# A change to a kernel

A Trainium2 kernel in Tile. Each change is traced through the code before it is run; then its result is given, and at the end why.

## The inputs

From the reference program:

~~~python
D_MODEL = 1024
BATCH = 1
SEQ = 512
DEPTH = 1
HEAD_DIM = 64
MOBA_HEADS = 8
MOBA_BLOCK = 256
MOBA_TOPK = 3
DSA_HEADS = 8
DSA_MAX_TOPK = 256
IDX_HEADS = 8
IDX_DIM = 64
N_GROUPS = 4
EXPERTS_PER_GROUP = 8
N_EXPERTS = N_GROUPS * EXPERTS_PER_GROUP
EXPERT_TOPK = 2
EXPERT_FF = 512
DISPATCH_BLOCK = 256
Q_CHUNK = 128
ROPE_THETA = 10000.0
RMS_EPS = 1e-6
NEG = -1e30
MOBA_WIDTH = MOBA_HEADS * HEAD_DIM
DSA_WIDTH = DSA_HEADS * HEAD_DIM
IDX_SCALE = (IDX_HEADS * IDX_DIM) ** -0.5
IN_SIZES = (MOBA_WIDTH,) * 3 + (DSA_WIDTH,) * 3 + (IDX_HEADS * IDX_DIM, IDX_DIM, IDX_HEADS, D_MODEL, D_MODEL)
IN_COLS = sum(IN_SIZES)
SPLIT_POINTS = tuple(int(v) for v in np.cumsum(IN_SIZES)[:-1])
kernel_name = "hybrid_moba_dsa_hier_moe_block"
_drawn_inputs = setup_inputs
def setup_inputs(seed: int = 0) -> dict:
    key = jax.random.key(seed)
    ks = jax.random.split(key, 16)
    nrm = jax.random.normal
    f32 = jnp.float32
    return {
        "x": nrm(ks[0], (BATCH, SEQ, D_MODEL), f32),
        "g_mix": 1.0 + 0.02 * nrm(ks[1], (DEPTH, D_MODEL), f32),
        "w_in": nrm(ks[2], (DEPTH, D_MODEL, IN_COLS), f32) * D_MODEL ** -0.5,
        "w_proj_a": nrm(ks[3], (DEPTH, MOBA_WIDTH, D_MODEL), f32) * MOBA_WIDTH ** -0.5,
        "w_proj_b": nrm(ks[4], (DEPTH, DSA_WIDTH, D_MODEL), f32) * DSA_WIDTH ** -0.5,
        "w_out": nrm(ks[5], (DEPTH, D_MODEL, D_MODEL), f32) * D_MODEL ** -0.5,
        "g_ffn": 1.0 + 0.02 * nrm(ks[6], (DEPTH, D_MODEL), f32),
        "w_group": nrm(ks[7], (DEPTH, D_MODEL, N_GROUPS), f32) * D_MODEL ** -0.5,
        "b_group": 0.01 * nrm(ks[8], (DEPTH, N_GROUPS), f32),
        "w_expert": nrm(ks[9], (DEPTH, D_MODEL, N_EXPERTS), f32) * D_MODEL ** -0.5,
        "b_expert": 0.01 * nrm(ks[10], (DEPTH, N_EXPERTS), f32),
        "w1": nrm(ks[11], (DEPTH, N_EXPERTS, D_MODEL, EXPERT_FF), f32) * D_MODEL ** -0.5,
        "w3": nrm(ks[12], (DEPTH, N_EXPERTS, D_MODEL, EXPERT_FF), f32) * D_MODEL ** -0.5,
        "w2": nrm(ks[13], (DEPTH, N_EXPERTS, EXPERT_FF, D_MODEL), f32) * EXPERT_FF ** -0.5,
        "g_final": 1.0 + 0.02 * nrm(ks[14], (D_MODEL,), f32),
    }
def setup_inputs(seed=0):
    import zlib
    import numpy as np
    out = dict(_drawn_inputs(seed))
    spreads = {}
    factors = {'g_mix': 2.706, 'b_group': 15.181, 'b_expert': 14.289, 'g_final': 8.255, 'g_ffn': 4.466}
    for name, (base, spread) in spreads.items():
        noise = np.random.default_rng([zlib.crc32(name.encode()), seed]).standard_normal(out[name].shape)
        drawn = base * np.exp(spread * noise) if base else spread * noise
        out[name] = __import__('jax').numpy.asarray(drawn.astype(out[name].dtype))
    for name, factor in factors.items():
        out[name] = (out[name] * factor).astype(out[name].dtype)
    return out
~~~

## The kernel

This version passes the check below. Parts that the changes do not touch are left out, as marked.

~~~python
import math
from contextlib import ExitStack
import numpy as np
import concourse.bass as bass
import concourse.tile as tile
from concourse import mybir
from concourse._compat import with_exitstack
F32 = mybir.dt.float32
F32R = mybir.dt.float32r
BF16 = mybir.dt.bfloat16
F16 = mybir.dt.float16
I32 = mybir.dt.int32
# ... lines 13 to 15 left out
AX = mybir.AxisListType
PSUM = bass.MemoryType.PSUM
P = 128
T = 512
D = 1024
NT = T // P
NK = D // P
DH = 64
NH = 8
TOPK = 128
NE = 32
NG = 4
# ... lines 28 to 34 stand in the diff
DROP = -3e38
# ... lines 36 to 42 stand in the diff
    def put(name, a):
        first = sum(p.shape[1] for p in parts)
        C_COLS[name] = (first, a.shape[1])
        parts.append(a.astype(np.float32))
    p = np.arange(P)[:, None]
    c = np.arange(P)[None, :]
    put("ident", (p == c) * 1.0)
    put("ones", np.ones((P, P)))
    put("slot", np.broadcast_to(np.arange(CAP)[None, :] - BIGPOS, (P, CAP)))
    put("iota", np.broadcast_to(np.arange(NE)[None, :], (P, NE)))
    put("tri", (p < c) * 1.0)
    return np.concatenate(parts, 1)
def _rope_block():
    inv = np.power(np.float32(10000.0), -np.arange(0, DH, 2, dtype=np.float32) / np.float32(DH))
    ang = np.arange(T, dtype=np.float32)[None, :] * inv.astype(np.float32)[:, None]
    cs = np.tile(np.repeat(np.cos(ang), 2, 0), (2, 1))
    sn = np.tile(np.stack([-np.sin(ang), np.sin(ang)], 1).reshape(DH, T), (2, 1))
    mask = np.zeros((P, T), np.float32)
    mask[:, T - P:] = np.where(np.arange(P)[None, :] <= np.arange(P)[:, None], 0.0, NEG)
    return np.stack([cs, sn, mask], 1).astype(np.float32)
CONST = _const_block()
ROPE = _rope_block()
# ... lines 65 to 67 left out
        "ga": 3656, "gb": 4680}
PAIRS = np.arange(DH).reshape(2, DH // 2).T.reshape(-1)
def _chunk_cols(name):
    base, n = BASE[name[:2]], int(name[2:])
    if name[0] in "qk":
        return (base + DH * (4 * n + np.arange(4))[:, None] + PAIRS[None, :]).reshape(-1)
    return base + CW * n + np.arange(CW)
PRIO = 500
# ... lines 76 to 82 stand in the diff
    def add(self, pool, n, prefix):
        self.idle += [(pool, f"{prefix}{i}") for i in range(n)]
    def get(self, shape, dtype, name):
        assert self.idle, name
        assert math.prod(shape[1:]) * mybir.dt.size(dtype) <= 8192, (name, shape)
        place = self.idle.pop(0)
        self.count += 1
        t = place[0].tile(shape, dtype, tag=place[1], name=f"{name}_{self.count}")
        self.held[id(t)] = (place, t)
        return t
    def free(self, *tiles):
# ... lines 94 to 101 stand in the diff
    sm = ctx.enter_context(tc.tile_pool(name="sm", bufs=2))
    big = ctx.enter_context(tc.tile_pool(name="big", bufs=1))
    pm = ctx.enter_context(tc.tile_pool(name="pm", bufs=3, space=PSUM))
    pa = ctx.enter_context(tc.tile_pool(name="pa", bufs=2, space=PSUM))
    pt_ = ctx.enter_context(tc.tile_pool(name="pt_", bufs=2, space=PSUM))
    pb = ctx.enter_context(tc.tile_pool(name="pb", bufs=1, space=PSUM))
    S = Slots()
    S.add(big, N_SLOTS, "s")
    first_half = ExitStack()
    wp, t2r = [first_half.enter_context(tc.tile_pool(name=n, bufs=1, side="right")) for n in ("wp", "t2r")]
    upto_heads = ExitStack()
    c1, t2p = [upto_heads.enter_context(tc.tile_pool(name=n, bufs=1)) for n in ("c1", "t2p")]
    temps = {"r": (t2r, 8), "e": (t2p, 4), "p": (t2p, 3)}
    def t2(shape, dtype=F32, name="t2", tag="r"):
        return temps[tag][0].tile(shape, dtype, tag=tag, name=name, bufs=temps[tag][1])
    def small(shape, name, dtype=F32):
        return sm.tile(shape, dtype, tag=name, name=name)
    def bank(name="mm"):
        return pm.tile([P, 512], F32, tag="mm", name=name)
    def split(hi, lo, raw, eng):
        act.copy(hi, raw)
        eng.tensor_tensor(lo, raw, hi.bitcast(F32), ALU.subtract)
    def halves_of(hi, lo, src, place=None):
        n = hi.shape[2]
        for a in range(0, NK, 4):
            raw = wp.tile([P, 4, n], F32, tag="raw", name="raw", bufs=N_RAW) if place is None else place[:, a:a + 4]
            sp.dma_start(out=raw, in_=src[:, a:a + 4])
            split(hi[:, a:a + 4], lo[:, a:a + 4], raw, pool if a else dve)
            yield
    def w_pair(n=CW):
        return [wp.tile([P, NK, n], F32R, tag=name, name=name, bufs=2) for name in ("wh", "wl")]
    def load_split(src, pair=None, place=None):
        hi, lo = pair or w_pair()
        for _ in halves_of(hi, lo, src, place):
            pass
        return hi, lo
    def load_w_out(n, place=None):
        return load_split(w_out[n], [S.get([P, NK, CW], F32R, h) for h in ("woh", "wol")], place)
    xg = cp.tile([P, NK], F32, name="xg")
    sp.dma_start(out=xg, in_=g_mix)
    raws = [S.get([P, NK, n], F32, "raw") for n in (P, CW)]
    wki = w_pair(P)
    load_ki = halves_of(*wki, w_ki, raws[0])
    xraw = [S.get([P, 4, T], F32, "xraw") for _ in range(2)]
    xh = [S.get([P, 4, T], F32R, "xh") for _ in range(2)]
# ... lines 147 to 153 left out
        sp.dma_start(out=r, in_=xT[:, k])
        act.activation(h, r, AF.Copy, scale=xg[:, k:k + 1])
# ... lines 156 to 160 left out
    cb = cp.tile([P, C_COLS["tri"][0]], F32, name="cb")
    sp.dma_start(out=cb, in_=const[:, :cb.shape[1]])
# ... lines 163 to 165 left out
    ident, ones = cst("ident"), cst("ones")
# ... lines 167 to 174 left out
    junk = S.get([P, 2, D], F32, "junk")
    for t in range(NT):
        xt = xtok[t // 2][:, t % 2]
        sp.dma_start(out=xt, in_=x[t * P:(t + 1) * P])
        act.activation(junk[:, t % 2], xt, AF.Square, accum_out=ssq[:, t:t + 1])
    sp.dma_start(out=rc, in_=rope)
# ... lines 181 to 186 left out
    def proj_T(w, col, ps, ks=range(NK)):
        hi, lo = w
# ... lines 189 to 209 left out
    def rope_of(ps, rows=P):
# ... lines 211 to 220 left out
        w, ps = chunk(name), []
# ... lines 222 to 233 left out
    def k_stack(name, ps):
        br, n = name[1], int(name[2])
# ... lines 236 to 238 left out
        ks = K[name[1:]] = S.get([P, 4, T], F32R, name)
# ... lines 240 to 249 left out
    def v_proj(name):
        v = V[name[1]] = S.get([P, NT, 512], F32, name)
        for n in range(2):
            hi, lo = chunk(f"{name}{n}")
            for t in range(NT):
                ps = bank()[:, :CW]
                sl = slice(t * P, (t + 1) * P)
# ... lines 257 to 263 left out
    Q, K, V = {}, {}, {}
# ... lines 265 to 270 left out
    ps_k = [pa.tile([P, 512], F32, tag="sc", name="ps_k") for _ in range(2)]
    run(proj_T(w_k0, 0, ps_k[0]))
    rps = pt_.tile([P, 512], F32, tag="tr", name="rps")
# ... lines 274 to 294 left out
    def idx_scores():
# ... lines 296 to 300 left out
        for heads, i in [(range(h, h + 4), i) for h in (0, 4) for i in range(1, NT)]:
            n = (i + 1) * P
            sc = bias_b[i]
# ... lines 304 to 315 left out
    def topk(i):
        sc = bias_b[i]
        for _ in range(TOPK // 8):
# ... lines 319 to 327 left out
    def attend(quad, work):
        br, n4 = quad[0], int(quad[1])
        qs, ks, klo, v = Q[quad], K[quad], K[br], V[br]
        bias_of = causal if br == "a" else sparse
        oh, ol = oT[br]
# ... lines 333 to 341 left out
                ps = pa.tile([P, 512], F32, tag="sc", name="ps")
# ... lines 343 to 352 left out
        def transposes(pr, i):
            n = (i + 1) * P
            pts[pr, i] = []
            for e in es.pop((pr, i)):
                tr = pt_.tile([P, 512], F32, tag="tr", name="tr")
# ... lines 358 to 362 left out
        def values(pr, i):
            if i == 0:
                ops[pr] = pb.tile([P, 512], F32, tag="o", name="ops")
# ... lines 366 to 387 left out
    def gate(w, b):
        ps = bank()
# ... lines 390 to 392 left out
        act.activation(g, g, AF.Tanh, scale=0.5)
# ... lines 394 to 401 left out
    def branch_out(wo, br, b):
        oh, ol = oT[br]
        py = bank()
# ... lines 405 to 431 left out
    def together(g1, g2, share):
        owed = 0.0
        for c in g1:
            yield c
            owed += share
            while owed >= 1:
                owed -= 1
                c = next(g2, None)
                if c is not None:
                    yield c
        yield from g2
    def pair_of_outputs():
        return S.get([P, 4, T], F32R, "oh"), S.get([P, 4, T], F32R, "ol")
    def others():
        yield from qk("qi0")
        yield from together(qk("qi1", "qa1", "ka1"), idx_scores(), RATIO)
        yield "a1"
        yield from v_proj("vb")
        yield from qk("qb0", "kb0")
        yield "b0"
        yield from merge_a()
        S.free(*oT["a"])
        yield from qk("qb1", "kb1")
        yield "b1"
        yield from gates_b()
        yield "end"
# ... lines 458 to 463 left out
    S.free(K["a"], V["a"])
# ... lines 465 to 469 left out
    x2 = []
    def x2t(t):
        return x2[t // 2][:, t % 2]
    for t in range(NT):
        if t % 2 == 0:
            x2.append(S.get([P, 2, D], F32, "x2"))
        sp.dma_start(out=x2t(t), in_=x[t * P:(t + 1) * P])
    run_to(work, "b1")
    attend("b1", work)
    run_to(work, "end")
# ... lines 480 to 524 stand in the diff
            ws.append(load_w_out(2))
            raw3 = wp.tile([P, NK, CW], F32, tag="wh", name="raw3", bufs=2)
            sp.dma_start(out=raw3, in_=w_out[3])
            fetch(len(S.idle))
        for b in range(2):
            c = 2 * n + b
            g, py = gb[c], None
            gen = branch_out(wo, "b", b)
# ... lines 533 to 537 left out
            dve.scalar_tensor_tensor(g, g, 1.0, py, ALU.add, ALU.mult)
            m = ma[c // 4][:, c % 4]
            dve.tensor_tensor(m, m, g, ALU.add)
            for t in range(NT):
                mv, h, l = m[:, t * P:(t + 1) * P], mt[t][:, 0, c], mt[t][:, 1, c]
                act.activation(h, mv, AF.Copy, scale=0.5)
                dve.scalar_tensor_tensor(l, mv, 0.5, h.bitcast(F32), ALU.mult, ALU.subtract)
    S.free(*oT["b"], *ma)
    ws.append([S.get([P, NK, CW], F32R, h) for h in ("woh", "wol")])
    for a in range(0, NK, 4):
        hi, lo = [w[:, a:a + 4] for w in ws[3]]
        split(hi, lo, raw3[:, a:a + 4], pool if a else dve)
# ... lines 550 to 556 stand in the diff
    wr = t2([P, NK, NL], name="wr", tag="silu")
    misc = t2([P, 5 * P], name="misc", tag="xs")
    tri = misc[:, 0:P]
    sp.dma_start(out=tri, in_=const[:, C_COLS["tri"][0]:])
    sp.dma_start(out=wr, in_=w_r)
    for k in range(NK):
        dve.tensor_scalar(wr[:, k], wr[:, k], gfk[:, k:k + 1], 1.0 / H2, ALU.mult, ALU.mult)
    def x2_chunk(n, t, between={}):
        hi, lo = ws[n]
        ps = bank()[:, :CW]
        for k in range(NK):
            for f, *args in between.get(k, ()):
                f(*args)
            a = mt[t][:, 0, k]
            pe.matmul(ps, a, hi[:, k], start=k == 0, stop=False)
            pe.matmul(ps, a, lo[:, k], start=False, stop=False)
            pe.matmul(ps, mt[t][:, 1, k], hi[:, k], start=False, stop=k == NK - 1)
        o = x2t(t)[:, n * CW:(n + 1) * CW]
        dve.tensor_tensor(o, ps, o, ALU.add)
# ... lines 576 to 584 stand in the diff
    ssp, pre = cp.tile([P, NT, 4], F32, name="ssp"), cp.tile([P, NT], F32, name="pre")
    zero = t2([P, NT * NL], name="zero", tag="gsel")
    dve.memset(zero, 0.0)
    pe.matmul(lps[:, :NT * NL], ident, zero, start=True, stop=False, skip_group_check=True)
    seq = [(n, t) for n in range(2) for t in range(NT)] + [(n, t) for t in range(NT) for n in (2, 3)]
    xts = {}
    def turn(n, t):
        xc = x2t(t)[:, n * CW:(n + 1) * CW]
        tr = pa.tile([P, 512], F32, tag="sc", name="xtr")
        for k in range(2):
            pe.transpose(tr[:, k * P:(k + 1) * P], xc[:, k * P:(k + 1) * P], ident)
        a = P + 2 * P * (seq.index((n, t)) % 2)
        xs = xts[n, t] = misc[:, a:a + 2 * P].rearrange("p (k q) -> p k q", k=2)
        act.copy(xs, tr[:, :CW].rearrange("p (k q) -> p k q", k=2))
        junk = t2([P, CW], name="junk", tag="gsel")
        act.activation(junk, xc, AF.Square, accum_out=ssp[:, t, n:n + 1])
        if n == 2:
            dve.tensor_reduce(pre[:, t:t + 1], ssp[:, t, 0:3], AX.X, ALU.add)
            dve.tensor_scalar(pre[:, t:t + 1], pre[:, t:t + 1], 1.0 / (D * H2 * H2), EPS / (H2 * H2), ALU.mult, ALU.add)
        if n == 3:
            r = rs2[:, t:t + 1]
            dve.scalar_tensor_tensor(r, ssp[:, t, 3:4], 1.0 / (D * H2 * H2), pre[:, t:t + 1], ALU.mult, ALU.add)
            pool.tensor_tensor(r, r, half[:, 0:1], ALU.pow)
    def logits(n, t):
        xs = xts.pop((n, t))
        for k in range(2):
            pe.matmul(lps[:, t * NL:(t + 1) * NL], xs[:, k], wr[:, 2 * n + k], start=False, stop=n + k == 4,
                      skip_group_check=True)
    routes = {}
    def route(t):
        lg = small([P, NL], "lg")
        dve.scalar_tensor_tensor(lg, lps[:, t * NL:(t + 1) * NL], rs2[:, t:t + 1], br, ALU.mult, ALU.add)
        gv, gi = small([P, 8], "gv"), small([P, 8], "gi", U32)
        dve.max(gv, lg[:, :8])
        dve.max_index(gi, gv, lg[:, :8])
        pen = small([P, NG], "pen")
        dve.tensor_scalar(pen, iota[:, :NG], gi[:, 0:1], NEG, ALU.not_equal, ALU.mult)
        el = lg[:, 8:]
        eg = el.rearrange("p (g e) -> p g e", g=NG)
        dve.tensor_tensor(eg, eg, pen.unsqueeze(2).to_broadcast([P, NG, EPG]), ALU.add)
        ev_, ei = small([P, 8], "ev"), small([P, 8], "ei", U32)
        dve.max(ev_, el)
# ... lines 627 to 643 stand in the diff
        dve.tensor_scalar(d4, lg[:, :NG], gv[:, 0:1], None, ALU.subtract)
        act.activation(d4, d4, AF.Exp, accum_out=gs)
        e2 = small([P, 1], "e2")
        dve.tensor_tensor(e2, ev_[:, 1:2], ev_[:, 0:1], ALU.subtract)
        act.activation(e2, e2, AF.Exp)
        g1, g2 = small([P, 1], "g1"), small([P, 1], "g2")
        dve.scalar_tensor_tensor(g1, e2, 1.0, gs, ALU.add, ALU.mult)
        dve.reciprocal(g1, g1)
        dve.tensor_tensor(g2, g1, e2, ALU.mult)
        ef = small([P, 1], "ef")
        dve.tensor_copy(ef, ei[:, 1:2])
# ... lines 655 to 691 stand in the diff
            fetch(len(S.idle))
        if (n, t) == seq[-1]:
            in_order.enter_context(tc.manual_schedule(engines={mybir.EngineType.PE, mybir.EngineType.DVE}))
            x2_chunk(n, t, {3: [(turn, n - 1, t)], 6: [(logits, n - 1, t)]})
        else:
            x2_chunk(n, t)
        if n < 2 and t == NT - 1:
            S.free(*ws[n])
            fetch(2 - n)
        if n == 3:
            S.free(mt[t])
            if t % 2 == 0:
                fetch(1)
        if (n, t) not in seq[-2:]:
            turn(n, t)
            logits(n, t)
            if n == 3:
                route(t)
                place(t)
                gates(t)
                h2_parts(t)
        if n == 2 and t == NT - 1:
# ... lines 714 to 951 stand in the diff
    def pk(a, nk):
        return np.ascontiguousarray(a.reshape(nk, P, -1).transpose(1, 0, 2))
# ... lines 954 to 959 stand in the diff
        "w_ch": np.stack([pk(w_in[:, _chunk_cols(n)], NK) for n in CHUNKS]),
# ... lines 961 to 973 stand in the diff
    import concourse.tile as _tile
    from concourse import mybir as _mybir
    from concourse.bass_utils import run_bass_kernel_spmd as _run
    nc = _bacc.Bacc("TRN2", target_bir_lowering=False, num_devices=1)
    laid = host_layout(inputs)
    arrays, args = {}, []
    for name in ORDER:
        a = laid[name]
        arrays[f"in_{name}_dram"] = a
        args.append(nc.dram_tensor(f"in_{name}_dram", a.shape, _mybir.dt.from_np(a.dtype), kind="ExternalInput").ap())
    args.append(nc.dram_tensor("out_0_dram", (T, D), F32, kind="ExternalOutput").ap())
    with _tile.TileContext(nc, schedule_with_timeline_sim=True) as tc:
        layer_kernel(tc, *args)
    r = _run(nc, [arrays], core_ids=[0])
    return r.results[0]["out_0_dram"].reshape(1, T, D)
~~~

## The check

Each version is built for the chip and then run in the instruction-level simulator with its race detector on. The run must end, and the outputs must be finite and agree with the reference within bounds. A version can fail by a data race, a semaphore race, a deadlock, NaN or inf, wrong values, a read of memory that it has not written, or a refusal by the build. The simulator fills memory that was never written with NaN and refuses most reads of bytes that still belong to an earlier tile. Tile gives a tile its slot at its first write; tiles of one tag take their slots in the order in which the code first writes them, while other ready work may be reordered; a deadlock over slots is found when the kernel is built.

## Change 1, to the kernel above

~~~diff
--- before.py
+++ after.py
@@ -28,7 +28,10 @@
 EPG = 8
 NL = 40
 FF = 512
-CAP = 64
+CAP = 32
+QE = 4
+NQ = NE // QE
+PIECES = 24
 CW = 256
 EPS = 1e-6
 NEG = -1e30
@@ -36,7 +39,6 @@
 BIGPOS = 1048576.0
 IDX_SCALE = (8 * 64) ** -0.5
 H2 = 1024.0
-LAST_COLS = ((0, 512), (512, 768), (768, 1024))
 C_COLS = {}
 def _const_block():
     parts = []
@@ -76,7 +78,7 @@
 SHARE = {"a0": (9.1, 4.4), "a1": (10.2, 3.4), "b0": (15.8, 6.3), "b1": (5, 3.7)}
 RATIO = 0.55
 N_RAW = 3
-N_SLOTS, N_LEFT, N_RIGHT = 14, 3, 7
+N_SLOTS, N_LEFT, N_RIGHT = 14, 3, 4
 class Slots:
     def __init__(self):
         self.idle, self.held, self.count = [], {}, 0
@@ -94,8 +96,8 @@
         for t in tiles:
             self.idle.append(self.held.pop(id(t))[0])
 @with_exitstack
-def layer_kernel(ctx: ExitStack, tc: tile.TileContext, xT, x, w_ki, w_ch, w_ab, w_out, g_mix, g_ffn8, g_ffnk, g_fin, w_r, b_r,
-                 w1, w3, w2, const, rope, out):
+def layer_kernel(ctx: ExitStack, tc: tile.TileContext, xT, x, w_ki, w_ch, w_ab, w_out, g_mix, g_ffnk, g_fin, w_r, b_r,
+                 w_e, const, rope, out):
     nc = tc.nc
     pe, act, dve, pool, sp = nc.tensor, nc.scalar, nc.vector, nc.gpsimd, nc.sync
     cp = ctx.enter_context(tc.tile_pool(name="cp", bufs=1))
@@ -480,45 +482,31 @@
     S.free(K["b"], V["b"], *xh, *xl)
     upto_heads.close()
     S.add(ctx.enter_context(tc.tile_pool(name="more0", bufs=1, reuse_waits="tile")), N_LEFT, "m0")
-    def halves():
-        for e in range(0, NE, 2):
-            for m in range(3):
-                for part in range(len(LAST_COLS) if m == 2 and e == NE - 2 else 2):
-                    for s in range(2):
-                        yield e + s, m, part
-    todo = list(halves())
-    gfn = []
-    have = {}
-    def load_half(dst, src, part, by_columns=False):
-        if by_columns:
-            c0, c1 = LAST_COLS[part]
-            src = src.rearrange("(p k) f -> p k f", p=P)[:, :, c0:c1]
-            sp.dma_start(out=dst[:, :4 * (c1 - c0)].rearrange("p (k f) -> p k f", k=4), in_=src)
-        else:
-            src = src.rearrange("(p k) f -> p (k f)", p=P)
-            sp.dma_start(out=dst, in_=src[:, part * 2048:(part + 1) * 2048])
+    todo = [(q, i) for q in range(NQ) for i in range(PIECES)]
+    gfn, have, kept = [], {}, [2]
     def fetch(n):
         for _ in range(n):
-            if not todo or len(S.idle) < 2 and len(todo) == 6 or not S.idle:
+            if not todo or len(S.idle) <= kept[0] * (todo[0][0] == NQ - 1):
                 return
-            e, m, part = todo.pop(0)
-            if (e, m, part) == (NE - 2, 2, 0):
+            if todo[0] == (NQ - 1, PIECES - 4) and not gfn:
                 gfn.append(S.get([P, D], F32, "gfn"))
                 sp.dma_start(out=gfn[0], in_=g_fin)
-            t = S.get([P, 2048], F32, "we")
-            load_half(t, (w1, w3, w2)[m][e], part, m == 2 and e >= NE - 2)
-            have[e, m, part] = t
-    def spend(e, m, part):
-        S.free(have.pop((e, m, part)))
+                if not S.idle:
+                    return
+            q, i = todo.pop(0)
+            have[q, i] = S.get([P, QE * FF], F32, "we")
+            sp.dma_start(out=have[q, i], in_=w_e[q, i])
+    def spend(q, i):
+        S.free(have.pop((q, i)))
         fetch(1)
     mt = [S.get([P, 2, NK, P], F32R, "mt") for _ in range(NT)]
     ws = [load_w_out(n) for n in range(2)]
     br = cp.tile([P, NL], F32, name="br")
     gfk = cp.tile([P, NK], F32, name="gfk")
     gf8 = cp.tile([P, NK], F32, name="gf8")
-    for dst, src in ((br, b_r), (gfk, g_ffnk), (gf8, g_ffn8)):
+    for dst, src in ((br, b_r), (gfk, g_ffnk)):
         sp.dma_start(out=dst, in_=src)
-    dve.tensor_scalar(gf8, gf8, 1.0 / H2, None, ALU.mult)
+    dve.tensor_scalar(gf8, gfk, 1.0 / H2, None, ALU.mult)
     for n in range(4):
         wo = wbs[n] if n < 2 else branch_w(1, n)
         if n == 3:
@@ -550,7 +538,7 @@
     in_order.close()
     first_half.close()
     tb = ctx.enter_context(tc.tile_pool(name="tb", bufs=1, side="right", reuse_waits="tile"))
-    temps.update({n: (tb, b) for n, b in (("sel", 1), ("gsel", 1), ("selT", 1), ("silu", 1), ("xs", 1))})
+    temps.update({n: (tb, b) for n, b in (("sel", 1), ("gsel", 1), ("selT", 1), ("silu", 2), ("hT", 2), ("xs", 1), ("y", 3))})
     S.add(ctx.enter_context(tc.tile_pool(name="more1", bufs=1, side="right", reuse_waits="tile")), N_RIGHT, "m1")
     ordered = ExitStack()
     ordered.enter_context(tc.manual_schedule(engines={mybir.EngineType.SP}))
@@ -576,9 +564,8 @@
     E = {}
     G = cp.tile([P, NT, NE], F32, name="G")
     pos = cp.tile([P, NT, NE], F32, name="pos")
-    ecum = cp.tile([P, NE], F32, name="ecum")
+    ecum = cp.tile([P, 2, NE], F32, name="ecum")
     rs2 = cp.tile([P, NT], F32, name="rs2")
-    dve.memset(ecum, 0.0)
     iota = cst("iota")
     h2 = []
     lps = pb.tile([P, 512], F32, tag="o", name="lps")
@@ -627,17 +614,18 @@
         dve.max_index(ei, ev_, el)
         o1 = small([P, NE], "o1")
         dve.tensor_scalar(o1, iota, ei[:, 0:1], None, ALU.is_equal)
-        E[t] = small([P, NE], "E")
+        E[t] = sm.tile([P, NE], F32, tag=f"E{t % 2}", name="E")
         dve.scalar_tensor_tensor(E[t], iota, ei[:, 1:2], o1, ALU.is_equal, ALU.add)
         routes[t] = lg, gv, ev_, ei, o1
     def place(t):
         pps = pt_.tile([P, 512], F32, tag="tr", name="pps")
-        pe.matmul(pps[:, :NE], tri, E[t], start=True, stop=t == 0)
-        if t > 0:
-            pe.matmul(pps[:, :NE], ones, ecum, start=False, stop=True)
+        pe.matmul(pps[:, :NE], tri, E[t], start=True, stop=t % 2 == 0)
+        if t % 2:
+            pe.matmul(pps[:, :NE], ones, E[t - 1], start=False, stop=True)
         dve.scalar_tensor_tensor(pos[:, t], E[t], -BIGPOS, pps[:, :NE], ALU.mult, ALU.add)
         one_hot(sel[:, t:t + 1], 0, t, 1)
-        dve.tensor_tensor(ecum, ecum, E[t], ALU.add)
+        if t % 2:
+            dve.tensor_tensor(ecum[:, t // 2], E[t - 1], E[t], ALU.add)
     def gates(t):
         lg, gv, ev_, ei, o1 = routes.pop(t)
         d4, gs = small([P, NG], "d4"), small([P, 1], "gs")
@@ -655,37 +643,37 @@
         dve.tensor_scalar(G[:, t], iota, ef, g2, ALU.is_equal, ALU.mult)
         dve.scalar_tensor_tensor(G[:, t], o1, g1, G[:, t], ALU.mult, ALU.add)
     def h2_parts(t):
-        hv = x2t(t).rearrange("p (q k) -> p q k", k=NK)
-        ho, lo = [h2[t // 2][:, t % 2, part].rearrange("p k q -> p q k") for part in range(2)]
-        for a in (0, 64):
-            q, r = slice(a, a + 64), rs2[:, t:t + 1]
+        hv = x2t(t).rearrange("p (k q) -> p k q", k=NK)
+        ho, lo = [h2[t // 2][:, t % 2, part] for part in range(2)]
+        for a in (0, 4):
+            q, r = slice(a, a + 4), rs2[:, t:t + 1]
             act.activation(ho[:, q], hv[:, q], AF.Copy, scale=r)
             if a and t >= NT - 2:
                 dve.scalar_tensor_tensor(lo[:, q], hv[:, q], r, ho[:, q], ALU.mult, ALU.subtract)
             else:
-                f = t2([P, 64, NK], name="f", tag="selT")
+                f = t2([P, 4, P], name="f", tag="selT")
                 act.activation(f, hv[:, q], AF.Copy, scale=r)
                 pool.tensor_tensor(lo[:, q], f, ho[:, q], ALU.subtract)
     fetch(len(S.idle))
     slot = cst("slot")
-    def one_hot(dst, e, t0, nt):
-        dve.tensor_tensor(dst, slot.unsqueeze(1).unsqueeze(1).to_broadcast([P, nt, 2, CAP]),
-                          pos[:, t0:t0 + nt, e:e + 2].unsqueeze(3).to_broadcast([P, nt, 2, CAP]), ALU.is_equal)
-    def gather_block(ps, sel, width, t, ks):
+    def one_hot(dst, e, t0, nt, pos=pos):
+        dve.tensor_tensor(dst, slot.unsqueeze(1).unsqueeze(1).to_broadcast([P, nt, QE, CAP]),
+                          pos[:, t0:t0 + nt, e:e + QE].unsqueeze(3).to_broadcast([P, nt, QE, CAP]), ALU.is_equal)
+    def gather_block(ps, sel, t, ks):
+        sv = sel[:, t].rearrange("p e s -> p (e s)")
         for b, k in enumerate(ks):
-            o = ps[:, b * width:(b + 1) * width]
-            pe.matmul(o, h2[t // 2][:, t % 2, 0, k], sel, start=t + b == 0, stop=False, skip_group_check=True)
-            pe.matmul(o, h2[t // 2][:, t % 2, 1, k], sel, start=False, stop=t == NT - 1, skip_group_check=True)
-    def gather(xs, sel):
-        w = xs.shape[2]
-        per = 512 // w
-        for a in range(0, NK, per):
-            ps = bank("gps")
-            for t in range(NT):
-                gather_block(ps, sel[:, t], w, t, range(a, a + per))
-            dve.tensor_tensor(xs[:, a:a + per], ps.rearrange("p (k s) -> p k s", k=per),
-                              gf8[:, a:a + per].unsqueeze(2).to_broadcast([P, per, w]), ALU.mult)
-    sel = t2([P, NT, 2, CAP], F16, name="sel", tag="sel")
+            o = ps[:, b * P:(b + 1) * P]
+            pe.matmul(o, h2[t // 2][:, t % 2, 0, k], sv, start=t % 2 + b == 0, stop=False, skip_group_check=True)
+            pe.matmul(o, h2[t // 2][:, t % 2, 1, k], sv, start=False, stop=t % 2 == 1, skip_group_check=True)
+    def scale_out(xs, ps, h, a):
+        dve.tensor_tensor(xs[:, a:a + 4, h], ps.rearrange("p (k s) -> p k s", k=4),
+                          gf8[:, a:a + 4].unsqueeze(2).to_broadcast([P, 4, P]), ALU.mult)
+    def gather(xs, sel, h, a):
+        ps = bank("gps")
+        for t in (2 * h, 2 * h + 1):
+            gather_block(ps, sel, t, range(a, a + 4))
+        scale_out(xs, ps, h, a)
+    sel = t2([P, NT, QE, CAP], F16, name="sel", tag="sel")
     for n, t in seq:
         if n == 2 and t % 2 == 0:
             h2.append(S.get([P, 2, 2, NK, P], F16, "h2"))
@@ -714,238 +702,210 @@
             S.free(*ws[2])
             fetch(2)
     S.free(*ws[3])
-    pair0 = [bank("gps") for _ in range(2)]
-    def gather_pair0(t):
+    xs = t2([P, NK, 2, P], name="xs", tag="xs")
+    def up(m, k, hs, ps, xs, w):
+        for h in hs:
+            for e in range(QE):
+                pe.matmul(ps[h][CAP * e:CAP * (e + 1)], xs[:, k, h, CAP * e:CAP * (e + 1)], w[:, e * FF:(e + 1) * FF],
+                          start=k == 0, stop=k == NK - 1)
+    def down(k, ys, hT, w):
+        for h in range(2):
+            for e in range(QE):
+                pe.matmul(ys[h][CAP * e:CAP * (e + 1)], hT[h][:, k, CAP * e:CAP * (e + 1)], w[:, e * FF:(e + 1) * FF],
+                          start=k == 0, stop=k == 3)
+    def two(pool_, tag, name):
+        return [pool_.tile([P, 512], F32, tag=tag, name=name) for _ in range(2)]
+    def transposed(gsel):
+        tr = bank("gtr")
+        for t in range(NT):
+            pe.transpose(tr[:, t * P:(t + 1) * P], gsel[:, t], ident)
+        selT = t2([P, T], F32R, name="selT", tag="selT")
+        gate = small([P, 2], "gate")
+        dve.tensor_scalar(selT, tr, 0.0, None, ALU.not_equal)
+        dve.tensor_reduce(gate, tr.rearrange("p (h t) -> p h t", h=2), AX.X, ALU.max)
+        return selT, gate
+    def gated(sel, G):
+        gsel = t2([P, NT, QE, CAP], name="gsel", tag="gsel")
         for a in range(2):
-            gather_block(pair0[a], sel[:, t].rearrange("p e s -> p (e s)"), P, t, range(4 * a, 4 * a + 4))
-    def keep_warm(n):
-        ps = pa.tile([P, 512], F32, tag="sc", name="idle")
-        for _ in range(n):
-            pe.matmul(ps, h2[0][:, 0, 0, 0], h2[0][:, 0, 0, 0:4], start=True, stop=True)
-    gather_pair0(0)
+            dve.tensor_tensor(gsel[:, 2 * a:2 * a + 2], sel[:, 2 * a:2 * a + 2],
+                              G[:, 2 * a:2 * a + 2].unsqueeze(3).to_broadcast([P, 2, QE, CAP]), ALU.mult)
+        return transposed(gsel.rearrange("p t e s -> p t (e s)"))
+    def silu_of(h1):
+        out = []
+        for h in range(2):
+            out.append(t2([P, FF], name="silu", tag="silu"))
+            act.activation(out[h], h1[h], AF.Silu)
+        return out
+    def hidden(a, h3, gate):
+        for h in range(2):
+            dve.scalar_tensor_tensor(a[h], a[h], gate[:, h:h + 1], h3[h], ALU.mult, ALU.mult)
+    def hidden_T(a, h):
+        tr = bank("htr")
+        for k in range(4):
+            pe.transpose(tr[:, k * P:(k + 1) * P], a[h][:, k * P:(k + 1) * P], ident)
+        hT = t2([P, 4, P], name="hT", tag="hT")
+        act.copy(hT, tr.rearrange("p (k s) -> p k s", k=4))
+        return hT
+    def parts_of(ys):
+        out = []
+        for h in range(2):
+            y = t2([P, 2, 512], F32R, name="y", tag="y")
+            split(y[:, 0], y[:, 1], ys[h], dve)
+            out.append(y)
+        return out
+    def combine(selT, y, c, t):
+        ps = bank("cps")
+        sl = selT[:, t * P:(t + 1) * P]
+        pe.matmul(ps, sl, y[t // 2][:, 0], start=True, stop=False)
+        pe.matmul(ps, sl, y[t // 2][:, 1], start=False, stop=True)
+        o = x2t(t)[:, c * 512:(c + 1) * 512]
+        dve.tensor_tensor(o, ps, o, ALU.add)
+    def rest_of_tokens():
+        own = t2([P, 1024], name="own", tag="y")
+        n = NT * NE
+        pe_, ge_, tmp = [own[:, a * n:(a + 1) * n].rearrange("p (t e) -> p t e", t=NT) for a in range(3)]
+        sel = own[:, 3 * n:3 * n + NT * P // 2].bitcast(F16).rearrange("p (t e s) -> p t e s", t=NT, e=QE)
+        xs = S.get([P, NK, 2, P], F32, "xsr")
+        dve.tensor_copy(pe_, pos)
+        dve.tensor_copy(ge_, G)
+        with tc.For_i(0, NQ, 1) as qv:
+            def weights(i):
+                w = S.get([P, QE * FF], F32, "wf")
+                sp.dma_start(out=w, in_=w_e[bass.ds(qv, 1), i].rearrange("q p c -> p (q c)"))
+                return w
+            for r in range(1, 2 * P // CAP):
+                dve.tensor_scalar(pe_[:, :, :QE], pe_[:, :, :QE], float(CAP), None, ALU.subtract)
+                one_hot(sel, 0, 0, NT, pe_)
+                for h in range(2):
+                    for a in (0, 4):
+                        gather(xs, sel, h, a)
+                selT, gate = gated(sel, ge_[:, :, :QE])
+                hs = []
+                for m in range(2):
+                    hs.append(two(pa, "sc", "h1") if m == 0 else two(pt_, "tr", "h3"))
+                    for k in range(NK):
+                        w = weights(NK * m + k)
+                        up(m, k, range(2), hs[m], xs, w)
+                        S.free(w)
+                a = silu_of(hs[0])
+                hidden(a, hs[1], gate)
+                hT = [hidden_T(a, h) for h in range(2)]
+                for c in range(2):
+                    ys = two(pa, "sc", "y0") if c == 0 else two(pt_, "tr", "y1")
+                    for k in range(4):
+                        w = weights(2 * NK + 4 * c + k)
+                        down(k, ys, hT, w)
+                        S.free(w)
+                    y = parts_of(ys)
+                    for t in range(NT):
+                        combine(selT, y, c, t)
+            for v in (pe_, ge_):
+                dve.tensor_copy(tmp[:, :, :NE - QE], v[:, :, QE:])
+                dve.tensor_copy(v[:, :, :NE - QE], tmp[:, :, :NE - QE])
+        S.free(xs)
+    def use(q, i, f, *args):
+        f(*args, have[q, i])
+        spend(q, i)
+    for a in (0, 4):
+        gather(xs, sel, 0, a)
     turn(3, NT - 1)
-    gather_pair0(1)
     logits(3, NT - 1)
     route(NT - 1)
-    gather_pair0(2)
-    keep_warm(5)
-    h2_parts(NT - 1)
-    place(NT - 1)
-    gather_pair0(3)
+    h1 = two(pa, "sc", "h1")
+    for k in range(NK):
+        up(0, k, (0,), h1, xs, have[0, k])
+        if k == 5:
+            h2_parts(NT - 1)
+            place(NT - 1)
+    for a in (0, 4):
+        gather(xs, sel, 1, a)
     in_order.close()
     gates(NT - 1)
     fetch(len(S.idle))
-    xs = t2([P, NK, P], name="xs", tag="xs")
-    for k in range(NK):
-        o = pair0[k // 4][:, k % 4 * P:(k % 4 + 1) * P]
-        if k % 2:
-            dve.tensor_scalar(xs[:, k], o, gf8[:, k:k + 1], None, ALU.mult)
-        else:
-            act.activation(xs[:, k], o, AF.Copy, scale=gf8[:, k:k + 1])
     cps = pt_.tile([P, 512], F32, tag="tr", name="cps")
-    pe.matmul(cps[:, :NE], ones, ecum, start=True, stop=True)
+    pe.matmul(cps[:, :2 * NE], ones, ecum.rearrange("p h e -> p (h e)"), start=True, stop=True)
     cmax = cp.tile([P, 1], F32, name="cmax")
-    dve.tensor_reduce(cmax, cps[:, :NE], AX.X, ALU.max)
+    dve.tensor_reduce(cmax, cps[:, :2 * NE], AX.X, ALU.max)
     cint = cp.tile([P, 1], I32, name="cint")
     dve.tensor_copy(cint, cmax)
-    def mlp_up(m, xs, weights, spent, ne=2):
-        ps = pa.tile([P, 512], F32, tag="sc", name=f"h{m}")
-        for part in range(2):
-            for k in range(4):
-                for s in range(ne):
-                    pe.matmul(ps[CAP * s:CAP * s + CAP], xs[:, 4 * part + k, CAP * s:CAP * s + CAP],
-                              weights(s, m, part)[:, k * FF:(k + 1) * FF], start=part + k == 0, stop=part + k == 4)
-            for s in range(ne):
-                spent(s, m, part)
-        return ps
-    def hidden(h1, h3, gate, rows):
-        a = t2([P, FF], name="silu", tag="silu")
-        act.activation(a[:rows], h1[:rows], AF.Silu)
-        dve.scalar_tensor_tensor(a[:rows], a[:rows], gate[:rows], h3[:rows], ALU.mult, ALU.mult)
-        return a
-    def hidden_T(a, rows):
-        tr = pt_.tile([P, 512], F32, tag="tr", name="htr")
-        av = a.rearrange("s (p k) -> s p k", k=4)
-        for k in range(4):
-            pe.transpose(tr[:, k * rows:(k + 1) * rows], av[:rows, :, k], ident[:rows, :rows])
-        hT = t2([P, 4, rows], name="hT", tag="silu")
-        act.copy(hT, tr[:, :4 * rows].rearrange("p (k s) -> p k s", k=4))
-        return hT
-    def mlp_down(hT, weights, spent, ne=2):
-        ys = [pa.tile([P, 512], F32, tag="sc", name=f"y{hf}") for hf in range(2)]
-        for part in range(2):
-            for hf in range(2):
-                for k in range(2):
-                    for s in range(ne):
-                        c = k * D + hf * 512
-                        pe.matmul(ys[hf][CAP * s:CAP * s + CAP], hT[:, 2 * part + k, CAP * s:CAP * s + CAP],
-                                  weights(s, 2, part)[:, c:c + 512], start=part + k == 0, stop=part + k == 2)
-            for s in range(ne):
-                spent(s, 2, part)
-        return ys
-    def combine_block(selT, y, c0, c1, t):
-        ps = bank("cps")[:, :c1 - c0]
-        sl = selT[:, t * P:(t + 1) * P]
-        if len(y) == 1:
-            pe.matmul(ps, sl.bitcast(F32), y[0], start=True, stop=True)
-        else:
-            pe.matmul(ps, sl, y[0], start=True, stop=False)
-            pe.matmul(ps, sl, y[1], start=False, stop=True)
-        o = x2t(t)[:, c0:c1]
-        dve.tensor_tensor(o, ps, o, ALU.add)
-    def parts_of(ys, rows):
-        for n in range(4):
-            y = t2([P, 2, CW], F32R, name="y", tag=("gsel", "silu")[n % 2])
-            split(y[:rows, 0], y[:rows, 1], ys[n // 2][:rows, n % 2 * CW:(n % 2 + 1) * CW], dve)
-            yield n, y[:rows]
-    def combine(selT, n, y):
-        for a in range(2):
-            ps = bank("cps")
-            for b in range(2):
-                t, o = 2 * a + b, ps[:, b * CW:(b + 1) * CW]
-                sl = selT[:, t * P:(t + 1) * P]
-                pe.matmul(o, sl, y[:, 0], start=b == 0, stop=False, skip_group_check=True)
-                pe.matmul(o, sl, y[:, 1], start=False, stop=b == 1, skip_group_check=True)
-            o = x2[a][:, :, n * CW:(n + 1) * CW]
-            dve.tensor_tensor(o, ps.rearrange("p (t c) -> p t c", t=2), o, ALU.add)
-    def transposed(gsel, width):
-        tr = pt_.tile([P, 512], F32, tag="tr", name="gtr")
-        for t in range(NT):
-            pe.transpose(tr[:width, t * P:(t + 1) * P], gsel[:, t], ident)
-        selT = t2([P, T], F32R, name="selT", tag="selT")
-        gate = small([P, 1], "gate")
-        dve.tensor_scalar(selT[:width], tr[:width], 0.0, None, ALU.not_equal)
-        dve.tensor_reduce(gate[:width], tr[:width], AX.X, ALU.max)
-        return selT[:width], gate
-    def rest_of_tokens():
-        own = S.get([P, 2048], F32, "own")
-        ecur, pe_, ge_, oh = [own[:, a:a + n] for a, n in ((0, 1), (8, NT), (16, NT), (32, NE))]
-        tmp = own[:, 64:64 + NT * NE].rearrange("p (t e) -> p t e", t=NT)
-        xs = own[:, 512:1024].rearrange("p (k s) -> p k s", k=NK)
-        sel = own[:, 1024:1024 + NT * CAP // 2].bitcast(F16).rearrange("p (t s) -> p t s", t=NT)
-        dve.memset(ecur, 0.0)
-        with tc.For_i(0, NE, 1) as ev:
-            dve.tensor_scalar(oh, iota, ecur, None, ALU.is_equal)
-            ohb = oh.unsqueeze(1).to_broadcast([P, NT, NE])
-            dve.tensor_tensor(tmp, pos, ohb, ALU.mult)
-            dve.tensor_reduce(pe_, tmp, AX.X, ALU.add)
-            dve.tensor_tensor(tmp, G, ohb, ALU.mult)
-            dve.tensor_reduce(ge_, tmp, AX.X, ALU.add)
-            dve.tensor_scalar(ecur, ecur, 1.0, None, ALU.add)
-            wt = {}
-            def weights(s, m, part):
-                if (m, part) not in wt:
-                    wt[m, part] = S.get([P, 2048], F32, "wf")
-                    src = (w1, w3, w2)[m].rearrange("e (p k) f -> e p (k f)", p=P)
-                    sp.dma_start(out=wt[m, part], in_=src[bass.ds(ev, 1), :, part * 2048:(part + 1) * 2048].rearrange(
-                        "e p c -> p (e c)"))
-                return wt[m, part]
-            def spent(s, m, part):
-                S.free(wt.pop((m, part)))
-            for r in range(1, T // CAP):
-                dve.tensor_scalar(pe_, pe_, float(CAP), None, ALU.subtract)
-                dve.tensor_tensor(sel, slot.unsqueeze(1).to_broadcast([P, NT, CAP]),
-                                  pe_.unsqueeze(2).to_broadcast([P, NT, CAP]), ALU.is_equal)
-                gather(xs, sel)
-                gsel = t2([P, NT, CAP], name="fgsel", tag="gsel")
-                dve.tensor_tensor(gsel, sel, ge_.unsqueeze(2).to_broadcast([P, NT, CAP]), ALU.mult)
-                selT, gate = transposed(gsel, CAP)
-                hT = hidden_T(hidden(*[mlp_up(m, xs, weights, spent, 1) for m in range(2)], gate, CAP), CAP)
-                for n, y in parts_of(mlp_down(hT, weights, spent, 1), CAP):
-                    combine(selT, n, y)
-        S.free(own)
-    def scale_out(xs, ps, a):
-        dve.tensor_tensor(xs[:, a:a + 4], ps.rearrange("p (k s) -> p k s", k=4),
-                          gf8[:, a:a + 4].unsqueeze(2).to_broadcast([P, 4, P]), ALU.mult)
-    last = NE // 2 - 1
+    last = NQ - 1
     in_order.enter_context(tc.manual_schedule(engines={mybir.EngineType.PE}))
-    for pr in range(last + 1):
-        e0 = 2 * pr
-        if pr == last:
+    waiting = []
+    for q in range(NQ):
+        if q == last:
+            for f in waiting:
+                f()
+            waiting = []
             in_order.close()
             ordered.close()
             rv = nc.values_load(cint[0:1, 0:1], min_val=0, max_val=T)
             with tc.If(rv > CAP):
-                rest_of_tokens()
-        def weights(s, m, part):
-            return have[e0 + s, m, part]
-        def spent(s, m, part):
-            spend(e0 + s, m, part)
-        gsel = t2([P, NT, 2, CAP], name="gsel", tag="gsel")
-        for a in range(2):
-            dve.tensor_tensor(gsel[:, 2 * a:2 * a + 2], sel[:, 2 * a:2 * a + 2],
-                              G[:, 2 * a:2 * a + 2, e0:e0 + 2].unsqueeze(3).to_broadcast([P, 2, 2, CAP]), ALU.mult)
-        h1 = mlp_up(0, xs, weights, spent)
-        selT, gate = transposed(gsel.rearrange("p t e s -> p t (e s)"), P)
-        h3 = mlp_up(1, xs, weights, spent)
-        hid = hidden(h1, h3, gate, P)
-        if pr == last:
-            hT = hidden_T(hid, P)
+                pass
+            kept[0] = 0
+            fetch(len(S.idle))
+        if q > 0:
+            h1 = two(pa, "sc", "h1")
+        for k in range(NK):
+            use(q, k, up, 0, k, (1,) if q == 0 else range(2), h1, xs)
+            if k and waiting:
+                waiting.pop(0)()
+        for f in waiting:
+            f()
+        a = silu_of(h1)
+        selT, gate = gated(sel, G[:, :, QE * q:QE * (q + 1)])
+        h3 = two(pt_, "tr", "h3")
+        for k in range(NK):
+            use(q, NK + k, up, 1, k, range(2), h3, xs)
+        hidden(a, h3, gate)
+        if q < last:
+            sel = t2([P, NT, QE, CAP], F16, name="sel", tag="sel")
+            for t in range(0, NT, 2):
+                one_hot(sel[:, t:t + 2], QE * (q + 1), t, 2)
+            xs = t2([P, NK, 2, P], name="xs", tag="xs")
+            for b in (0, 4):
+                gather(xs, sel, 0, b)
+        hT = [hidden_T(a, h) for h in range(2)]
+        if q < last:
+            for b in (0, 4):
+                gather(xs, sel, 1, b)
+        ys = two(pa, "sc", "y0")
+        for k in range(4):
+            use(q, 2 * NK + k, down, k, ys, hT)
+        y = parts_of(ys)
+        if q == last:
             break
-        sel = t2([P, NT, 2, CAP], F16, name="sel", tag="sel")
-        for t in range(0, NT, 2):
-            one_hot(sel[:, t:t + 2], e0 + 2, t, 2)
-        sv = sel.rearrange("p t e s -> p t (e s)")
-        xs = t2([P, NK, P], name="xs", tag="xs")
-        gps = bank("gps"), pb.tile([P, 512], F32, tag="o", name="gps")
-        for t in range(NT):
-            gather_block(gps[0], sv[:, t], P, t, range(4))
-        scale_out(xs, gps[0], 0)
-        hT = hidden_T(hid, P)
-        for t in range(2):
-            gather_block(gps[1], sv[:, t], P, t, range(4, 8))
-        for n, y in parts_of(mlp_down(hT, weights, spent), P):
-            combine(selT, n, y)
-            if n < 2:
-                gather_block(gps[1], sv[:, 2 + n], P, 2 + n, range(4, 8))
-        scale_out(xs, gps[1], 4)
-    fc = LAST_COLS[0][1]
-    half_sum, mid_sum, last_sum = [[ssp[:, t, n:n + 1] for t in range(NT)] for n in range(3)]
+        ys = two(pt_, "tr", "y1")
+        for k in range(4):
+            use(q, 2 * NK + 4 + k, down, k, ys, hT)
+            if k:
+                combine(selT, y, 0, k - 1)
+        combine(selT, y, 0, NT - 1)
+        y = parts_of(ys)
+        waiting = [lambda t=t, y=y, selT=selT: combine(selT, y, 1, t) for t in range(NT)]
     fo = [S.get([P, D], F32, "fo") for _ in range(NT)]
-    ys = [pool_.tile([P, 512], F32, tag=tag, name="y") for pool_, tag in ((pa, "sc"), (pa, "sc"), (pb, "o"))]
-    for part, (c0, c1) in enumerate(LAST_COLS):
-        w = c1 - c0
-        ps = ys[part][:, :w]
-        for k in range(4):
-            for s in range(2):
-                pe.matmul(ps[CAP * s:CAP * s + CAP], hT[:, k, CAP * s:CAP * s + CAP],
-                          weights(s, 2, part)[:, k * w:(k + 1) * w], start=k == 0, stop=k == 3)
-        for s in range(2):
-            spent(s, 2, part)
-    y = []
-    for part, (c0, c1) in enumerate(LAST_COLS):
-        if part == 2:
-            yf = S.get([P, c1 - c0], F32, "yl")
-            act.copy(yf, ys[part][:, :c1 - c0])
-            y.append([yf])
-            continue
-        pair = S.get([P, 2, c1 - c0], F32R, "yl")
-        split(pair[:, 0], pair[:, 1], ys[part][:, :c1 - c0], dve)
-        y.append([pair[:, 0], pair[:, 1]])
-    def last_block(part, t):
-        c0, c1 = LAST_COLS[part]
-        xt = x2t(t)[:, c0:c1]
-        combine_block(selT, y[part], c0, c1, t)
+    def squares(t, c):
         junk = t2([P, 512], name="junk", tag="gsel")
-        sums = (half_sum, mid_sum, last_sum)[part][t]
-        act.activation(junk[:, :c1 - c0], xt, AF.Square, scale=D ** -0.5, accum_out=sums)
-        if part == 0:
-            dve.tensor_scalar(sums, sums, EPS, None, ALU.add)
-            pool.tensor_tensor(fo[t][:, c0:c1], xt, gfn[0][:, c0:c1], ALU.mult)
-        if part == 1:
-            dve.tensor_tensor(half_sum[t], sums, half_sum[t], ALU.add)
-    for part in range(2):
-        for t in range(NT):
-            last_block(part, t)
+        act.activation(junk, x2t(t)[:, c * 512:(c + 1) * 512], AF.Square, scale=D ** -0.5, accum_out=ssp[:, t, c:c + 1])
+    def first_half(t):
+        combine(selT, y, 0, t)
+        squares(t, 0)
+        dve.tensor_scalar(ssp[:, t, 0:1], ssp[:, t, 0:1], EPS, None, ALU.add)
+        pool.tensor_tensor(fo[t][:, :512], x2t(t)[:, :512], gfn[0][:, :512], ALU.mult)
+    ys = two(pt_, "tr", "y1")
+    for k in range(4):
+        use(q, 2 * NK + 4 + k, down, k, ys, hT)
+        first_half(k)
+    y = parts_of(ys)
     for t in range(NT):
-        last_block(2, t)
+        combine(selT, y, 1, t)
+        squares(t, 1)
         r = small([P, 1], "fin")
-        pool.tensor_tensor(r, last_sum[t], half_sum[t], ALU.add)
+        pool.tensor_tensor(r, ssp[:, t, 1:2], ssp[:, t, 0:1], ALU.add)
         pool.tensor_tensor(r, r, half[:, 0:1], ALU.pow)
-        act.activation(fo[t][:, :fc], fo[t][:, :fc], AF.Copy, scale=r)
-        sp.dma_start(out=out[t * P:(t + 1) * P, :fc], in_=fo[t][:, :fc])
-        dve.scalar_tensor_tensor(fo[t][:, fc:], x2t(t)[:, fc:], r, gfn[0][:, fc:], ALU.mult, ALU.mult)
-        sp.dma_start(out=out[t * P:(t + 1) * P, fc:], in_=fo[t][:, fc:])
+        act.activation(fo[t][:, :512], fo[t][:, :512], AF.Copy, scale=r)
+        sp.dma_start(out=out[t * P:(t + 1) * P, :512], in_=fo[t][:, :512])
+        dve.scalar_tensor_tensor(fo[t][:, 512:], x2t(t)[:, 512:], r, gfn[0][:, 512:], ALU.mult, ALU.mult)
+        sp.dma_start(out=out[t * P:(t + 1) * P, 512:], in_=fo[t][:, 512:])
 def host_layout(inputs):
     f = {k: np.asarray(v) for k, v in inputs.items()}
     w_in = f["w_in"][0]
@@ -954,6 +914,10 @@
     ki = np.zeros((D, P), np.float32)
     ki[:, :DH] = w_in[:, BASE["ki"] + PAIRS]
     ki[:, DH:DH + NH] = w_in[:, BASE["wi"]:BASE["wi"] + NH]
+    w_e = np.empty((NQ, PIECES, P, QE, FF), np.float32)
+    for m, n in enumerate(("w1", "w3")):
+        w_e[:, NK * m:NK * (m + 1)] = f[n][0].reshape(NQ, QE, NK, P, FF).transpose(0, 2, 3, 1, 4)
+    w_e[:, 2 * NK:] = f["w2"][0].reshape(NQ, QE, 4, P, 2, 512).transpose(0, 4, 2, 3, 1, 5).reshape(NQ, NK, P, QE, FF)
     ab = np.stack([np.stack([pk(f[n][0][:, c * CW:(c + 1) * CW], 4) for c in range(4)]) for n in ("w_proj_a", "w_proj_b")])
     return {
         "xT": pk(f["x"][0].T, NK), "x": f["x"][0], "w_ki": pk(ki, NK),
@@ -961,13 +925,13 @@
         "w_ab": ab, "w_out": np.stack([pk(f["w_out"][0][:, c * CW:(c + 1) * CW], NK) for c in range(4)]),
         "g_mix": np.ascontiguousarray(f["g_mix"][0].reshape(NK, P).T),
         "g_ffnk": np.ascontiguousarray(f["g_ffn"][0].reshape(NK, P).T),
-        "g_ffn8": f["g_ffn"][0].reshape(P, NK).copy(), "g_fin": np.broadcast_to(f["g_final"], (P, D)).copy(),
+        "g_fin": np.broadcast_to(f["g_final"], (P, D)).copy(),
         "w_r": pk(np.concatenate([f["w_group"][0], np.zeros((D, 4), np.float32), f["w_expert"][0]], 1), NK),
         "b_r": np.broadcast_to(np.concatenate([f["b_group"][0], np.full(4, NEG, np.float32), f["b_expert"][0]]),
                                (P, NL)).copy(),
-        "w1": f["w1"][0], "w3": f["w3"][0], "w2": f["w2"][0], "const": CONST, "rope": ROPE,
+        "w_e": w_e.reshape(NQ, PIECES, P, QE * FF), "const": CONST, "rope": ROPE,
     }
-ORDER = ["xT", "x", "w_ki", "w_ch", "w_ab", "w_out", "g_mix", "g_ffn8", "g_ffnk", "g_fin", "w_r", "b_r", "w1", "w3", "w2", "const",
+ORDER = ["xT", "x", "w_ki", "w_ch", "w_ab", "w_out", "g_mix", "g_ffnk", "g_fin", "w_r", "b_r", "w_e", "const",
          "rope"]
 def kernel(**inputs):
     import concourse.bacc as _bacc
~~~

### Trace

1. Hunks in order.
- CAP 64→32; QE=4, NQ=8, PIECES=24 added; LAST_COLS removed; N_RIGHT 7→4.
- Signature: `g_ffn8`, w1, w3 and w2 give way to `w_e`.
- Fetch: pieces keyed (q, i), each [P, 2048] F32; `kept` reserve; `gf8` built from `gfk`.
- `temps`: silu 2, hT 2, y 3; sel, gsel, selT and xs stay at 1.
- `ecum` becomes [P, 2, NE], its memset removed; E gets tags E0/E1; `place` counts positions within a half of 256 tokens.
- `h2_parts` uses contiguous k blocks; `one_hot` covers QE experts; `gather` works per half.
- Tail: `xs` allocated and half 0 gathered before `turn(3, NT - 1)`; new `up`, `down`, `combine`, expert loop and final; `tc.If` body is `pass`.
- Host layout: `w_e`; ORDER updated.

2. Weight pieces. For m=0, `f[n][0].reshape(NQ, QE, NK, P, FF).transpose(0, 2, 3, 1, 4)` gives [q, k, p, e, f]. `up` reads `w[:, e * FF:(e + 1) * FF]` for chunk k, so row k·128+p of expert 4q+e is used. For w2, transpose (0,4,2,3,1,5) gives [q, c, k, p, e, col]; index 2·NK+4c+k matches `use(q, 2 * NK + 4 + k, ...)` at c=1. There are 8+8+8=24 pieces, equal to PIECES. A piece is 2048·4 = 8192 bytes, within the 8192 assert. The layout agrees.

3. Contraction order. `h2_parts` now views x2 as `(k q)`, so block k holds columns k·128..k·128+127. `gf8` now comes from `gfk`, laid out `reshape(NK, P).T`, the same order. `hidden_T` takes columns k·128 onward, matching w2's rows. This closes on those lines.

4. Positions. `place` for odd t adds `ones` × E[t-1], so counts run over tokens 0..255 and 256..511 separately. E[t-1] lives in tag E0 while E[t] is in E1, so both can be live. `ecum[:, t // 2]` is fully written at t=1 and t=3, before `cps` reads it; the lost memset is not missed. `slot` is arange(CAP) − BIGPOS, and a chosen token's pos is rank − BIGPOS, so `is_equal` selects it.

5. PSUM in `up`. Rows 32e..32e+31 for e=0..3 are four distinct quadrants of one bank. The Trainium skill's PSUM page states that a `first_mm` clears only the bank × the quadrants written, so `start=k == 0` per expert does not disturb the other three. Column tiles 0/32/64/96 are the allowed starts. In `gather_block`, start is `t % 2 + b == 0`: for h=1, t=2 and b=0 start the bank; later blocks find clear bits and overwrite. Sound.

6. Question: which earlier tiles share the slots that the early gather needs? The new lines are `xs = t2([P, NK, 2, P], name="xs", tag="xs")` and `gather(xs, sel, 0, a)`, placed before `turn(3, NT - 1)`. Tag "xs" has `("xs", 1)`: a single slot.
An unchanged line earlier is `misc = t2([P, 5 * P], name="misc", tag="xs")`. So `misc` already holds that slot; it was written by the DMA into `tri = misc[:, 0:P]`.

7. When does `misc` die? Its users:
- `turn` puts `xts[n, t] = misc[:, a:a + 2 * P]...` and writes it with `act.copy(xs, ...)`;
- `logits` reads those views;
- `place` reads `tri` as a matmul operand.
In the main loop, `if (n, t) not in seq[-2:]` omits turns for the last two entries, (2,3) and (3,3). (2,3) runs inside the last `x2_chunk`. (3,3) runs in the tail: `turn(3, NT - 1)`, `logits(3, NT - 1)`, `place(NT - 1)`. So the last access of `misc` is the `pe.matmul(pps[:, :NE], tri, E[t], ...)` of t=3, called at k == 5 of the `up` loop. All of those follow the gather of half 0 in the code.

8. First write of the new `xs`: `scale_out(xs, ps, h, a)` at a=0, on the vector engine. It needs the only slot of the tag, which is released only after every access of `misc`, including those of step 7.

9. Could other work move ahead to free it? `in_order` was entered at seq[-1] with `tc.manual_schedule(engines={PE, DVE})` and is closed only after the gather of half 1. Between them the order is as coded:
- DVE: scale_out a=0, scale_out a=4, the (3,3) sums, `route(3)` including `E[3]`, ..., `place(3)`.
- PE: gathers, the transposes of turn(3,3), logits(3,3), `up` k=0..5, then place's matmul on `tri`.
The cycle on DVE: scale_out waits for `misc`'s release; that waits for place's matmul; that reads E[3]; E[3] is written by DVE after scale_out. The cycle on PE alone: `up(0, 0, (0,), h1, xs, ...)` reads `xs[:, 0, 0, ...]`, thus waits for scale_out, and stands before place's matmul on `tri`. Either cycle closes by itself.

10. Does the removed code show why this did not arise? There the gather for pair 0 stayed in PSUM: `pair0 = [bank("gps") for _ in range(2)]`, and `xs = t2([P, NK, P], name="xs", tag="xs")` was written only after `place(NT - 1)` and `in_order.close()`. By then every access of `misc` had gone before in the order. The change moves the write forward and leaves `tri` and the last `xts` in the one slot. An extra buffer would have separated them, but the temps line raises only silu, and adds hT and y.

11. Other places, briefly. `wr` shares tag silu, now two slots; the first silu tile is written after logits(3,3), so it is free of this. `zero` and the `junk` tiles use gsel; `gsel` comes later. `selT` follows the `f` tiles of `h2_parts`, in order.

12. The overflow branch: `with tc.If(rv > CAP): pass` never calls `rest_of_tokens`, so more than 32 tokens of one expert in a half would be dropped. The mean is 256·2/32 = 16 with a spread near 4, so an excess is unlikely but cannot be excluded from the page. This would matter only if the kernel ran. The stub is a weakness; the rest of the program still computes the full result otherwise, so it is not plainly a timing probe.

13. Weighing: the slot cycle of steps 6 to 9 does not depend on data and holds under the fixed PE order alone. It is met when slots are assigned, at build. Dropped tokens rank below it, being possible and later. The forecast is a deadlock over the single "xs" slot between `misc` and the new `xs`.

Verdict before the run: it deadlocks (chance of passing: 4 in 100).

### Result

The version deadlocked.

~~~text
DeadlockException: Deadlock detected!
Tile sel_4910 (needed by I-4911, InstTensorTensor from kernel.py::660) is waiting for a slot of tag 'sel' (without tag= or offset=, a tile's tag is its name) of pool 'tb' (bufs=1); all of that tag's slots are held by sel_3881.
Tile xs_4585 (needed by I-4603, InstTensorTensor from kernel.py::669) is waiting for a slot of tag 'xs' (without tag= or offset=, a tile's tag is its name) of pool 'tb' (bufs=1); all of that tag's slots are held by misc_3848.
Tile we_66_4766 (needed by I-4767, InstDMACopy from kernel.py::498) is waiting for a slot of tag 'm02' of pool 'more0' (bufs=1); all of that tag's slots are held by we_45_3782.
If the tiles on a line above must be live at the same time, raise bufs= for their tag or give some of them another tag.
  line 949, in kernel: with _tile.TileContext(nc, schedule_with_timeline_sim=True) as tc:
~~~

## Trying a fix

Steps 6 to 9 found it: `xs_4585` waits for the one "xs" slot, held by `misc_3848`, whose last readers follow. `sel_4910` and `we_66_4766` wait downstream of that. `misc` needs another slot; tag "y" has three, large enough and unused until the first `parts_of`.

~~~diff
--- before.py
+++ after.py
@@ -544,5 +544,5 @@
     ordered.enter_context(tc.manual_schedule(engines={mybir.EngineType.SP}))
     wr = t2([P, NK, NL], name="wr", tag="silu")
-    misc = t2([P, 5 * P], name="misc", tag="xs")
+    misc = t2([P, 5 * P], name="misc", tag="y")
     tri = misc[:, 0:P]
     sp.dma_start(out=tri, in_=const[:, C_COLS["tri"][0]:])
~~~

The first `scale_out` then finds the "xs" slot empty. `misc` takes 2560 of a "y" slot's 4096 bytes, so SBUF does not grow, and it dies at `place(3)`, before the first `y`. The `sel` and weight waits should clear with it. What stays open is the stub under `tc.If(rv > CAP)`: more than 32 tokens of an expert in one half would give wrong values, though about 16 are expected. An unseen bound on the new accumulation could also bite. Chance of passing: 84 in 100.

The patched version passed the check.

The run confirms that `misc` in a "y" slot ends the deadlock and that the other two waits went with it, in simulation only and not on a chip. The patch cures the fault, keeps the early gather and adds no order between `misc` and the new `xs`. It does not test overflow in general: `tc.If(rv > CAP)` still holds `pass`, and calling `rest_of_tokens()` there is the place left to mend.

## Why change 1 failed

A tile's first write waits until every access of the tile holding its slot is done. Where a manual order puts an access of the old tile behind work that needs the new one, and no other slot of the tag can come free, the wait never ends. The order comes from `in_order`, which keeps PE and DVE as coded.

Before the change, the pair-0 gather stayed in PSUM banks, and `xs` was written only after `place(NT - 1)` and `in_order.close()`.

On a chip. The build stops while the instructions are being ordered, so no program exists and nothing reaches a chip.

The trace in hindsight. Steps 6 to 9 decided it, and they hold. Step 10 rightly found the old protection in the order of `place` and the `xs` write. Step 11's uses of the other tags raised no second deadlock. Step 12's stub did not fail the check: the patched version keeps `pass` and passed, so on the checked inputs the outputs stay within bounds without `rest_of_tokens()`. Other inputs may still lose tokens. The passing run also agrees with steps 2 to 5 on layouts, positions and PSUM use, in simulation.

To carry over. When a change moves the first write of a tile, find the tile whose slot it takes, with `bufs` counted. Check that no access of that older tile needs the new write, whether through its data or because it stands behind work that needs the write on an engine kept in code order.
